# A change to a kernel

A Trainium2 kernel in Tile for eight cores. Each change is traced through the code before it is run; then its result is given, and at the end why.

## The inputs

From the reference program:

~~~python
D_MODEL = 2048
BATCH = 1
SEQ = 256
DEPTH = 2
CHUNK = 64
N_EVEN = (DEPTH + 1) // 2
N_ODD = DEPTH // 2
D_A = D_MODEL // 2
A_HEADS = 8
A_HEAD_DIM = D_A // A_HEADS
CONV_W = 4
LRU_C = 8.0
D_B = D_MODEL // 2
B_GROUPS = 8
B_GROUP_DIM = D_B // B_GROUPS
B_BLOCK = 128
C_HEADS = 8
C_HEAD_DIM = (D_MODEL // 2) // C_HEADS
D_C = C_HEADS * C_HEAD_DIM
SB_QBLOCK = 128
D_D = D_MODEL // 2
POOL_WINDOWS = (2, 4, 8, 16)
D_GROUPS = len(POOL_WINDOWS)
D_GROUP_DIM = D_D // D_GROUPS
D_FF = -(-8 * D_MODEL // (3 * 256)) * 256
ALPHA = (2 * DEPTH) ** 0.25
BETA = (8 * DEPTH) ** -0.25
EPS = 1e-5
kernel_name = "hybrid_rglru_gmlp_stickbreak_pool_deepnorm"
_first_inputs = setup_float32
_narrow_inputs = setup_float32
~~~

The reference program's inputs, by name, type and shape, before any split over the cores:

~~~text
x: bfloat16 [1, 256, 2048]
c: bfloat16 [1, 2048]
ada_w: bfloat16 [2, 2048, 12288]
ada_b: bfloat16 [2, 12288]
norm_g: bfloat16 [2, 2, 2048]
norm_b: bfloat16 [2, 2, 2048]
ffn_w_gate: bfloat16 [2, 2048, 5632]
ffn_w_up: bfloat16 [2, 2048, 5632]
ffn_w_down: bfloat16 [2, 5632, 2048]
ab_w_in: bfloat16 [1, 2048, 4096]
ab_conv_w: bfloat16 [1, 4, 1024]
ab_conv_b: bfloat16 [1, 1024]
ab_w_r: bfloat16 [1, 8, 128, 128]
ab_b_r: bfloat16 [1, 8, 128]
ab_w_i: bfloat16 [1, 8, 128, 128]
ab_b_i: bfloat16 [1, 8, 128]
ab_lambda: bfloat16 [1, 1024]
ab_vnorm_g: bfloat16 [1, 1024]
ab_vnorm_b: bfloat16 [1, 1024]
ab_w_s: bfloat16 [1, 8, 128, 128]
ab_b_s: bfloat16 [1, 8, 128]
ab_w_out: bfloat16 [1, 2048, 2048]
cd_w_in: bfloat16 [1, 2048, 4096]
cd_w_pool: bfloat16 [1, 4, 256, 256]
cd_pool_scale: bfloat16 [1, 1024]
cd_w_out: bfloat16 [1, 2048, 2048]
~~~

## The kernel

This version passes the check below.

~~~python
from concourse import mybir
import concourse.bass as bass
from concourse.masks import make_identity
BF = mybir.dt.bfloat16
F32 = mybir.dt.float32
ACT = mybir.ActivationFunctionType
OP = mybir.AluOpType
AX = mybir.AxisListType
ALL = ("core_a", "core_b", "hbm")
G8 = [list(range(8))]
H_Y0, H_R0, H_A0, H_A1, H_R1, H_Y1, H_R2 = 11, 17, 57, 64, 67, 83, 93
ALPHA = 4 ** 0.25
EPS = 1e-5
def input_shard_spec():
    return {
        "ffn_w_gate": (None, None, ALL),
        "ffn_w_up": (None, None, ALL),
        "ffn_w_down": (None, ALL, None),
        "ab_w_in": (None, ALL, None),
        "ab_w_out": (None, None, ALL),
        "cd_w_out": (None, None, ALL),
        "ab_w_r": (None, ALL, None, None),
        "ab_w_i": (None, ALL, None, None),
        "ab_b_r": (None, ALL, None),
        "ab_b_i": (None, ALL, None),
        "ab_lambda": (None, ALL),
        "ab_conv_w": (None, None, ALL),
        "ab_conv_b": (None, ALL),
        "ab_vnorm_g": (None, ALL),
        "ab_vnorm_b": (None, ALL),
        "ab_w_s": (None, ALL, None, None),
        "ab_b_s": (None, ALL, None),
        "norm_g": (None, None, ALL),
        "norm_b": (None, None, ALL),
    }
R_VG, R_VB, R_BS = 0, 32, 64
R_ADA, R_NG, R_NB, R_PS, R_CW, R_BR, R_BI, R_LAM, R_CB = 1, 33, 41, 65, 73, 77, 78, 79, 80
def kernel(tc, ins, outs):
    nc = tc.nc
    pid = nc.partition_id()
    with (
        tc.sbuf_pool(name="const", bufs=1) as cp,
        tc.sbuf_pool(name="wts", bufs=1) as wp,
        tc.sbuf_pool(name="acts", bufs=1) as ap,
        tc.sbuf_pool(name="scr", bufs=2) as sp,
        tc.psum_pool(name="mm", bufs=6) as pm,
        tc.psum_pool(name="aux", bufs=2) as pa,
        tc.manual_schedule(engines={mybir.EngineType.SP, mybir.EngineType.PE, mybir.EngineType.DVE, mybir.EngineType.Activation}),
    ):
        body(tc, nc, pid, ins, outs[0], cp, wp, ap, sp, pm, pa)
def body(tc, nc, pid, ins, out, cp, wp, ap, sp, pm, pa):
    V, S, T, P, SY = nc.vector, nc.scalar, nc.tensor, nc.gpsimd, nc.sync
    def mm():
        return pm.tile([128, 512], F32, name="mm")
    def aux(dt=F32):
        return pa.tile([128, 512 if dt == F32 else 1024], dt, name="aux", tag="aux")
    hist = []
    small, held = [], []
    def load(dst, src):
        i = SY.dma_start(out=dst, in_=src)
        for d_, s_ in small[:2] if len(hist) > 1 else ():
            SY.dma_start(out=d_, in_=s_)
            small.pop(0)
        n = 1
        for d in dst.shape:
            n *= d
        keep = 8 if len(hist) <= 20 else 3 if n > 170000 else 4
        if len(hist) >= keep:
            tc.add_manual_dep(
                i.ins, hist[-keep].ins.name,
                mybir.DependencyInfo(mybir.DependencyClass.Sync, mybir.DependencyReason.DATA),
                reason="keep few loads in flight")
        if held:
            tc.add_manual_dep(
                i.ins, held.pop().ins.name,
                mybir.DependencyInfo(mybir.DependencyClass.Sync, mybir.DependencyReason.DATA),
                reason="let an exchange go first")
        hist.append(i)
    W = {}
    QORD = (3, 0, 1, 2)
    def load_ada(l, t):
        v = ins["ada_w"][l].rearrange("(p k) (t n) -> p k t n", p=128, t=6)
        W["ada", l, t] = ts = []
        for h in range(2):
            t_ = wp.tile([128, 8, 256], BF, name="ada", bufs=6)
            ts.append(t_)
            for j in range(2):
                load(t_[:, 4 * j:4 * j + 4, :], v[:, 8 * h + 4 * j:8 * h + 4 * j + 4, t, bass.ds(pid * 256, 256)])
                yield
    def load_wout(l, name):
        v = ins[name][0].rearrange("(k p) n -> p k n", p=128)
        W["wout", l] = ts = []
        for h in range(4):
            t_ = wp.tile([128, 4, 256], BF, name="wout", bufs=4)
            ts.append(t_)
            load(t_[:], v[:, 4 * h:4 * h + 4, :])
            yield
    def load_gu(l):
        W["gu", l] = res = []
        for a, (c0, n) in enumerate(((0, 384), (384, 320))):
            res.append([[], []])
            for c in range(4):
                for h, nm in enumerate(("ffn_w_gate", "ffn_w_up")):
                    t_ = wp.tile([128, 4, n], BF, name=f"gu{a}", bufs=8)
                    res[-1][h].append(t_)
                    load(t_[:], ins[nm][l].rearrange("(k p) n -> p k n", p=128)[:, 4 * c:4 * c + 4, c0:c0 + n])
                    yield
    wd5 = wp.tile([128, 2048], BF, name="wd5")
    def load_wd(l):
        W["wd", l] = ws = []
        for k in range(6):
            n = 128 if k < 5 else 64
            t_ = wp.tile([128, 2048], BF, name="wd", bufs=5) if k < 5 else wd5
            ws.append(t_)
            for h in range(2):
                load(t_[0:n, h * 1024:(h + 1) * 1024], ins["ffn_w_down"][l][k * 128:k * 128 + n, h * 1024:(h + 1) * 1024])
                yield
    def load_win0():
        W["win", 0] = t_ = wp.tile([128, 2, 4096], BF, name="win")
        v = ins["ab_w_in"][0].rearrange("(k p) n -> p k n", p=128)
        for q in QORD:
            for h in range(2):
                c0 = q * 1024 + h * 512
                load(t_[:, :, c0:c0 + 512], v[:, :, c0:c0 + 512])
                yield
    def load_win1():
        W["win", 1] = t_ = wp.tile([128, 16, 512], BF, name="win1", tag="win")
        v = ins["cd_w_in"][0].rearrange("(k p) (t n) -> p k t n", p=128, t=4)
        for q in (1, 0, 2, 3):
            for h in range(4):
                load(t_[:, 4 * h:4 * h + 4, q * 128:(q + 1) * 128], v[:, 4 * h:4 * h + 4, q, bass.ds(pid * 128, 128)])
                yield
    def load_wpool():
        W["wpool"] = t_ = ap.tile([128, 4, 2, 256], BF, name="wpool", tag="wp", bufs=1)
        load(t_[:], ins["cd_w_pool"][0].rearrange("g (a p) e -> p g a e", p=128))
        yield
    def weights():
        for t in range(2):
            yield from load_ada(0, t)
        yield from load_win0()
        yield from load_ada(0, 2)
        yield from load_wout(0, "ab_w_out")
        yield from load_ada(0, 3)
        yield from load_ada(0, 4)
        yield from load_gu(0)
        yield from load_ada(0, 5)
        yield from load_wd(0)
        for l, t in ((1, 0), (1, 1)):
            yield from load_ada(l, t)
        yield from load_win1()
        yield from load_wout(1, "cd_w_out")
        yield from load_wpool()
        for t in range(2, 5):
            yield from load_ada(1, t)
        yield from load_gu(1)
        yield from load_ada(1, 5)
        yield from load_wd(1)
    stream = weights()
    count = [0]
    def pump(upto, hold=None):
        while count[0] < upto:
            next(stream, None)
            count[0] += 1
        if hold is not None and count[0] == upto:
            held.append(hold)
    idf = cp.tile([128, 128], F32, name="idf")
    make_identity(nc, idf[:])
    cc16 = cp.tile([128, 16], BF, name="cc16")
    S.dma_start(out=cc16[:], in_=ins["c"][0].rearrange("(p k) -> p k", p=128))
    xo = cp.tile([128, 2, 256], BF, name="xo")
    S.dma_start(out=xo[:], in_=ins["x"][0].rearrange("(t p) d -> p t d", p=128)[:, :, bass.ds(pid * 256, 256)])
    lamc = cp.tile([128, 1], BF, name="lamc")
    S.dma_start(out=lamc[:], in_=ins["ab_lambda"].rearrange("a p -> p a"))
    rowsa = cp.tile([128, 128], BF, name="rowsa")
    V.memset(rowsa[:], 0.0)
    rows = cp.tile([128, 128], BF, name="rows")
    V.memset(rows[:], 0.0)
    adab = ins["ada_b"].rearrange("l (t r) -> (l t) r", t=6)
    for j in range(2):
        S.dma_start(out=rowsa[12 * j:12 * j + 12, :], in_=adab[:, bass.ds(pid * 256 + j * 128, 128)])
    wri = cp.tile([128, 2, 128], BF, name="wri")
    wsr = cp.tile([128, 128], BF, name="wsr")
    small.extend((
        (rows[R_VG:R_VG + 1, :], ins["ab_vnorm_g"][:, :]),
        (rows[R_VB:R_VB + 1, :], ins["ab_vnorm_b"][:, :]),
        (rows[R_BS:R_BS + 1, :], ins["ab_b_s"][0]),
        (rows[R_NG:R_NG + 8, :], ins["norm_g"].rearrange("a b (j n) -> (a b j) n", j=2)),
        (rows[R_NB:R_NB + 8, :], ins["norm_b"].rearrange("a b (j n) -> (a b j) n", j=2)),
        (rows[R_PS:R_PS + 8, :], ins["cd_pool_scale"].rearrange("a (e n) -> (a e) n", e=8)),
        (rows[R_CW:R_CW + 4, :], ins["ab_conv_w"][0]),
        (rows[R_BR:R_BR + 1, :], ins["ab_b_r"][0]),
        (rows[R_BI:R_BI + 1, :], ins["ab_b_i"][0]),
        (rows[R_CB:R_CB + 1, :], ins["ab_conv_b"][:, :]),
        (wri[:, 0, :], ins["ab_w_r"][0, 0]),
        (wri[:, 1, :], ins["ab_w_i"][0, 0]),
        (wsr[:], ins["ab_w_s"][0, 0]),
    ))
    for _ in range(5):
        d_, s_ = small.pop(0)
        S.dma_start(out=d_, in_=s_)
    pump(16)
    win0 = W["win", 0]
    zs = [wp.tile([128, 8, 256], BF, name="zs", tag="wd", bufs=5) for _ in range(4)]
    idb = cp.tile([128, 128], BF, name="idb")
    V.tensor_copy(out=idb[:], in_=idf[:])
    th = sp.tile([128, 16], F32, name="thc", bufs=1)
    S.activation(out=th[:], in_=cc16[:], func=ACT.Tanh, scale=0.5)
    V.tensor_scalar(out=th[:], in0=th[:], scalar1=0.5, scalar2=0.5, op0=OP.mult, op1=OP.add)
    csil = cp.tile([128, 16], BF, name="csil")
    V.tensor_tensor(out=csil[:], in0=th[:], in1=cc16[:], op=OP.mult)
    la = cp.tile([128, 1], F32, name="la")
    S.activation(out=la[:], in_=lamc[:], func=ACT.Softplus, scale=-1.0)
    onf = cp.tile([128, 128], F32, name="onf")
    V.memset(onf[:], 1.0)
    warm = cp.tile([128, 1], F32, name="warm")
    S.activation(out=warm[:], in_=onf[:, 0:1], func=ACT.Gelu_apprx_tanh)
    onb = cp.tile([128, 1], BF, name="onb")
    V.memset(onb[:], 1.0)
    nhalf = cp.tile([128, 2], F32, name="nhalf")
    V.memset(nhalf[:], -0.5)
    px = pm.tile([128, 1024], BF, name="px", tag="mm")
    for j in range(2):
        for t in range(2):
            T.transpose(px[:, j * 256 + t * 128: j * 256 + t * 128 + 128], xo[:, t, j * 128:(j + 1) * 128], idb[:])
    ax = ap.tile([128, 2, 256], F32, name="ax", bufs=1)
    V.tensor_scalar(out=ax[:].rearrange("p a b -> p (a b)"), in0=px[:, 0:512], scalar1=ALPHA, scalar2=None, op0=OP.mult)
    adav = cp.tile([128, 2, 6, 2], F32, name="adav")
    def ada(l, t, fill=0):
        aw = W["ada", l, t]
        pz = aux()
        r0 = 6 * l + t
        T.matmul(pz[:, 0:2], lhsT=rowsa[:], rhs=idb[:, r0:r0 + 13:12], start=True, stop=True)
        for k in range(16):
            for j in range(2):
                T.matmul(pz[:, j:j + 1], lhsT=aw[k // 8][:, k % 8, j * 128:(j + 1) * 128], rhs=csil[:, k:k + 1],
                         start=False, stop=True, skip_group_check=True)
            if k in (7, 11) and fill:
                warmup(fill)
        V.tensor_copy(out=adav[:, l, t, :], in_=pz[:, 0:2])
    def warmup(n):
        pt = aux()
        for _ in range(n):
            T.matmul(pt[:], lhsT=idb[:], rhs=con["cdg"][:].rearrange("p a b -> p (a b)"), start=True, stop=True)
    def ng(l, s):
        return con["vecs"][:, R_NG + 4 * l + 2 * s:R_NG + 4 * l + 2 * s + 2]
    def nb(l, s):
        return con["vecs"][:, R_NB + 4 * l + 2 * s:R_NB + 4 * l + 2 * s + 2]
    def make_G(l, s):
        la_, t0 = (l, 3) if s == 0 else (l + 1, 0)
        gv = cp.tile([128, 3, 2], F32, name=f"gv{l}{s}")
        V.scalar_tensor_tensor(out=gv[:, 0, :], in0=adav[:, la_, t0 + 1, :], scalar=1.0, in1=ng(l, s), op0=OP.add, op1=OP.mult)
        V.scalar_tensor_tensor(out=gv[:, 1, :], in0=adav[:, la_, t0 + 1, :], scalar=1.0, in1=nb(l, s), op0=OP.add, op1=OP.mult)
        V.tensor_tensor(out=gv[:, 1, :], in0=gv[:, 1, :], in1=adav[:, la_, t0, :], op=OP.add)
        V.tensor_scalar(out=gv[:, 2, :], in0=gv[:, 0, :], scalar1=-1.0, scalar2=None, op0=OP.mult)
        return gv
    def gate1p(l, t):
        g = cp.tile([128, 2], F32, name=f"g1p{l}{t}")
        V.tensor_scalar(out=g[:], in0=adav[:, l, t, :], scalar1=1.0, scalar2=None, op0=OP.add)
        return g
    con, res = {}, {}
    def consts1():
        pv = aux(BF)
        T.transpose(pv[:, 0:128], rows[:], idb[:])
        vecs = cp.tile([128, 128], F32, name="vecs")
        V.tensor_copy(out=vecs[:], in_=pv[:, 0:128])
        pbc = aux()
        for i, r in enumerate((R_VG, R_VB, R_BS)):
            T.matmul(pbc[:, i * 128:(i + 1) * 128], lhsT=idb[:, r:r + 1].broadcast_to([128, 128]), rhs=rows[:], start=True, stop=True)
        vgb = cp.tile([128, 2, 128], BF, name="vgb")
        V.tensor_copy(out=vgb[:].rearrange("p a b -> p (a b)"), in_=pbc[:, 0:256])
        bsb = cp.tile([128, 128], F32, name="bsb")
        V.tensor_copy(out=bsb[:], in_=pbc[:, 256:384])
        pw = aux(BF)
        T.transpose(pw[:, 0:128], wsr[:], idb[:])
        wst = cp.tile([128, 128], BF, name="wst")
        V.tensor_copy(out=wst[:], in_=pw[:, 0:128])
        V.memset(wst[64:128, 0:64], 0.0)
        con.update(vecs=vecs, vgb=vgb, bsb=bsb, wst=wst)
    def consts2():
        vecs = con["vecs"]
        Kp = cp.tile([128, 2], F32, name="Kp")
        V.tensor_scalar(out=Kp[:, 0:1], in0=la[:], scalar1=4.0, scalar2=None, op0=OP.mult)
        V.tensor_scalar(out=Kp[:, 1:2], in0=la[:], scalar1=-4.0, scalar2=None, op0=OP.mult)
        hb = cp.tile([128, 2], F32, name="hb")
        V.tensor_scalar(out=hb[:], in0=vecs[:, R_BR:R_BR + 2], scalar1=0.5, scalar2=None, op0=OP.mult)
        cdg = cp.tile([128, 4, 128], BF, name="cdg")
        for j in range(4):
            V.tensor_scalar(out=cdg[:, j, :], in0=idb[:], scalar1=vecs[:, R_CW + j:R_CW + j + 1], scalar2=None, op0=OP.mult)
        ngb = cp.tile([128, 2, 8], F32, name="ngb")
        V.tensor_scalar(out=ngb[:, 0, :], in0=vecs[:, R_NG:R_NG + 8], scalar1=ALPHA, scalar2=None, op0=OP.mult)
        V.tensor_scalar(out=ngb[:, 1, :], in0=vecs[:, R_NB:R_NB + 8], scalar1=ALPHA, scalar2=None, op0=OP.mult)
        con.update(Kp=Kp, hb=hb, cdg=cdg, ngb=ngb)
    ada(0, 0)
    consts1()
    consts2()
    ada(0, 1, 1)
    sc1 = cp.tile([128, 2], F32, name="sc1")
    V.tensor_scalar(out=sc1[:], in0=adav[:, 0, 1, :], scalar1=1.0, scalar2=None, op0=OP.add)
    hT = ap.tile([128, 2, 256], BF, name="hT", tag="mb", bufs=1)
    for j in range(2):
        V.tensor_scalar(out=hT[:, j, :], in0=px[:, j * 256:(j + 1) * 256], scalar1=sc1[:, j:j + 1],
                        scalar2=adav[:, 0, 0, j:j + 1], op0=OP.mult, op1=OP.add)
    warmup(2)
    zr = [ap.tile([128, 2, 8, 256], BF, name="zr", tag="ev8", bufs=4) for _ in range(2)]
    mneg = cp.tile([128, 3, 128], BF, name="mneg")
    P.memset(mneg[:], 0.0)
    for b in (0, 2):
        P.affine_select(out=mneg[:, b, :], in_=mneg[:, b, :], pattern=[[1, 128]], compare_op=OP.is_gt, fill=-1e30,
                        base=0, channel_multiplier=-1)
    nu = cp.tile([128, 2, 128], F32, name="nu")
    P.memset(nu[:], -(128.0 ** 0.5))
    P.affine_select(out=nu[:, 0, :], in_=nu[:, 0, :], pattern=[[-1, 128]], compare_op=OP.is_ge, fill=0.0,
                    base=0, channel_multiplier=1)
    act5 = cp.tile([128, 256], BF, name="act5")
    P.memset(act5[64:128, :], 0.0)
    P.memset(wd5[64:128, :], 0.0)
    def stats_finish(rcv, n):
        tot = sp.tile([128, 4], F32, name="tot")
        V.tensor_reduce(out=tot[:], in_=rcv[:].rearrange("p r s -> p s r"), axis=AX.X, op=OP.add)
        mrs = sp.tile([128, 6], F32, name="mrs", bufs=2)
        V.tensor_scalar(out=mrs[:, 0:4], in0=tot[:], scalar1=1.0 / n, scalar2=None, op0=OP.mult)
        m2 = sp.tile([128, 2], F32, name="m2")
        V.tensor_tensor(out=m2[:], in0=mrs[:, 0:2], in1=mrs[:, 0:2], op=OP.mult)
        V.tensor_tensor(out=m2[:], in0=mrs[:, 2:4], in1=m2[:], op=OP.subtract)
        V.tensor_scalar(out=m2[:], in0=m2[:], scalar1=0.0, scalar2=EPS, op0=OP.max, op1=OP.add)
        P.tensor_tensor(out=mrs[:, 4:6], in0=m2[:], in1=nhalf[:], op=OP.pow)
        return mrs
    def residual_bufs():
        rcv = ap.tile([128, 2, 8, 258], BF, name="rcv", tag="ev8", bufs=4)
        ste = ap.tile([128, 8, 4], F32, name="ste", bufs=2)
        return rcv, ste
    def residual_norm(cc, sems, prs, ax, g1p, gvf, rcv, ste, hold):
        r = ap.tile([128, 2, 256], F32, name="r", bufs=1)
        snd = ap.tile([128, 2, 258], BF, name="snd", bufs=2)
        rb = ap.tile([128, 2, 2, 256], BF, name="rbf", bufs=1)
        for j in range(2):
            V.scalar_tensor_tensor(out=r[:, j, :], in0=prs(j), scalar=g1p[:, j:j + 1], in1=ax[:, j, :], op0=OP.mult, op1=OP.add)
            if j == 0:
                gv = gvf()
                for i, c in ((0, 2), (1, 1)):
                    V.tensor_copy(out=snd[:, :, 256 + i], in_=gv[:, c, :])
            S.activation(out=snd[:, j, 0:256], in_=r[:, j, :], func=ACT.Copy, scale=gv[:, 0, j:j + 1])
            i_ = cc.remote_dma_broadcast_einops(rcv[:, j], snd[:, j], remote_sem=sems[j], repeat="R p f -> S p R f")
            cc.wait_inc(sems[j], i_, acquire=[rcv[:, j]])
        e = stats_send(cc, sems[2], r, rb, ste)
        pump(16 + hold, e)
        return r
    def stats_send(cc, sem, r, rb, ste):
        st = ap.tile([128, 4], F32, name="st", bufs=2)
        pst = aux()
        for j in range(2):
            V.tensor_copy(out=rb[:, 0, j, :], in_=r[:, j, :])
            S.activation(out=rb[:, 1, j, :], in_=r[:, j, :], func=ACT.Square)
        for q in range(2):
            for t in range(2):
                for j in range(2):
                    T.matmul(pst[:, 2 * q + t:2 * q + t + 1], lhsT=rb[:, q, j, t * 128:(t + 1) * 128], rhs=onb[:, 0:1],
                             start=j == 0, stop=j == 1)
        e = V.tensor_copy(out=st[:], in_=pst[:, 0:4])
        i_ = cc.remote_dma_broadcast_einops(ste[:], st[:], remote_sem=sem, repeat="R p f -> S p R f")
        cc.wait_inc(sem, i_, acquire=[ste[:]])
        return e
    def stats_bcast(ste):
        mrs = res["mrs"] = stats_finish(ste, 2048)
        mb = ap.tile([128, 2, 256], F32, name="mb", tag="mb", bufs=1)
        for q in range(2):
            pb = aux()
            for t in range(2):
                T.matmul(pb[:, t * 128:(t + 1) * 128], lhsT=mrs[:, 4 * q + t:4 * q + t + 1].broadcast_to([128, 128]), rhs=idf[:], start=True, stop=True)
            if q == 0:
                V.tensor_copy(out=mb[:, 0, :], in_=pb[:, 0:256])
            else:
                S.activation(out=mb[:, 1, :], in_=pb[:, 0:256], func=ACT.Copy)
        return mb
    def next_ax(r, mb, l, s, eng=V):
        ax = ap.tile([128, 2, 256], F32, name="ax", bufs=1)
        eng.tensor_tensor(out=ax[:], in0=r[:], in1=mb[:, 0:1, :].broadcast_to([128, 2, 256]), op=OP.subtract)
        eng.tensor_tensor(out=ax[:], in0=ax[:], in1=mb[:, 1:2, :].broadcast_to([128, 2, 256]), op=OP.mult)
        for j in range(2):
            c = 4 * l + 2 * s + j
            eng.tensor_scalar(out=ax[:, j, :], in0=ax[:, j, :], scalar1=ngb[:, 0, c:c + 1], scalar2=ngb[:, 1, c:c + 1],
                            op0=OP.mult, op1=OP.add)
        return ax
    def ln_tile(ps, mb, a=0, b=128, shift=0, eng=None):
        z1 = sp.tile([128, 256], F32, name="z1", bufs=2)
        V.scalar_tensor_tensor(out=z1[a:b, :], in0=mb[a:b, 0, :], scalar=ps[a:b, 256:257], in1=ps[a:b, 0:256], op0=OP.mult, op1=OP.add)
        z2 = sp.tile([128, 256], F32, name="z2", bufs=2)
        (eng or V).tensor_tensor(out=z2[a - shift:b - shift, :], in0=z1[a:b, :], in1=mb[a:b, 1, :], op=OP.mult)
        return z2
    def half_k(pt, w, rcv, j):
        for R in range(8):
            T.matmul(pt[:, 0:258], lhsT=w(2 * R + j), rhs=rcv[:, j, R, :], start=(j == 0 and R == 0), stop=(j == 1 and R == 7))
    def ffn_hidden(rcv, ste, gu):
        act = ap.tile([128, 5, 256], BF, name="act", bufs=1)
        gl = ap.tile([128, 16, 128], BF, name="gl", tag="gl", bufs=1)
        def wsl(h, m):
            return lambda k: gu[m // 3][h][k // 4][:, k % 4, (m % 3) * 128:(m % 3) * 128 + 128]
        def epilogue(m, pg, pu, mb):
            bc = sp.tile([128, 2], F32, name="bc", bufs=3)
            S.activation(out=bc[:, 0:1], in_=pg[:, 257:258], func=ACT.Copy)
            S.activation(out=bc[:, 1:2], in_=pu[:, 257:258], func=ACT.Copy)
            zu = ln_tile(pu, mb, eng=P)
            zg = ln_tile(pg, mb)
            sg = sp.tile([128, 256], F32, name="sg", bufs=1)
            S.activation(out=sg[:], in_=zg[:], func=ACT.Silu, bias=bc[:, 0:1])
            V.scalar_tensor_tensor(out=act[:, m, :], in0=zu[:], scalar=bc[:, 1:2], in1=sg[:], op0=OP.add, op1=OP.mult)
        first = [mm() for _ in range(6)]
        for n, (c, j) in enumerate(((0, 0), (1, 0), (0, 1), (1, 1), (2, 0), (2, 1), (3, 0), (3, 1))):
            if c == 3 and j == 1:
                continue
            for i in range(6):
                w = wsl(i % 2, i // 2)
                ks = (4 * c + j, 4 * c + 2 + j) if c < 3 else (12, 14, 13, 15)
                for k in ks:
                    T.matmul(first[i][:, 0:258], lhsT=w(k), rhs=rcv[:, k % 2, k // 2, :], start=k == 0, stop=k == 15)
            if n == 3:
                mb = stats_bcast(ste)
        for m in range(3):
            epilogue(m, first[2 * m], first[2 * m + 1], mb)
        for c in range(4):
            for h in range(2):
                V.tensor_copy(out=gl[:, 4 * c:4 * c + 4, h * 64:(h + 1) * 64], in_=gu[1][h][c][:, :, 256:320])
        for m in range(3, 5):
            pts = [mm(), mm()]
            for h in range(2):
                for j in range(2):
                    half_k(pts[h], wsl(h, m), rcv, j)
            epilogue(m, pts[0], pts[1], mb)
        pt = mm()
        for j in range(2):
            half_k(pt, lambda k: gl[:, k, :], rcv, j)
        bc = sp.tile([128, 2], F32, name="bc", bufs=3)
        S.activation(out=bc[0:64, 0:1], in_=pt[0:64, 257:258], func=ACT.Copy)
        S.activation(out=bc[0:64, 1:2], in_=pt[64:128, 257:258], func=ACT.Copy)
        zg = ln_tile(pt, mb, 0, 64)
        sg = sp.tile([128, 256], F32, name="sg", bufs=1)
        S.activation(out=sg[0:64, :], in_=zg[0:64, :], func=ACT.Silu, bias=bc[0:64, 0:1])
        zu = ln_tile(pt, mb, 64, 128, 64)
        V.scalar_tensor_tensor(out=act5[0:64, :], in0=zu[0:64, :], scalar=bc[0:64, 1:2], in1=sg[0:64, :], op0=OP.add, op1=OP.mult)
        return act, mb
    def ffn_bufs():
        snd2 = ap.tile([128, 2, 8, 256], BF, name="snd2", tag="ev8", bufs=4)
        rc2 = ap.tile([128, 2, 8, 256], BF, name="rc2", tag="ev8", bufs=4)
        return snd2, rc2
    def ffn_down(cc, sems, act, wd, snd2, rc2, gap, mid, holds=(None, None)):
        def part(pd, dt_, ks):
            for k in ks:
                T.matmul(pd[:, 0:256], lhsT=wd[k][:, dt_ * 128:(dt_ + 1) * 128], rhs=act[:, k, :] if k < 5 else act5[:],
                         start=k == 0, stop=k == 5)
        def evac(pd, j, s_):
            if s_ % 2 == 0:
                return V.tensor_copy(out=snd2[:, j, s_, :], in_=pd[:, 0:256])
            return S.activation(out=snd2[:, j, s_, :], in_=pd[:, 0:256], func=ACT.Copy)
        for j in range(2):
            s0 = 0
            if j == 0:
                s0 = 5
                pds = [mm() for _ in range(s0)]
                for s_ in range(s0):
                    part(pds[s_], 2 * s_, range(5))
                gap()
                for s_ in range(s0):
                    part(pds[s_], 2 * s_, (5,))
                    evac(pds[s_], 0, s_)
            for s_ in range(s0, 8):
                pd = mm()
                part(pd, 2 * s_ + j, range(6))
                e = evac(pd, j, s_)
            if holds[j]:
                pump(16 + holds[j], e)
            i_ = cc.remote_dma_broadcast_einops(rc2[:, j], snd2[:, j], remote_sem=sems[j], rearrange="R p S f -> S p R f")
            cc.wait_inc(sems[j], i_, acquire=[rc2[:, j]])
            if j == 0:
                mid()
        def prs(j):
            pr = mm()
            for R in range(8):
                T.matmul(pr[:, 0:256], lhsT=idb[:], rhs=rc2[:, j, R, :], start=R == 0, stop=R == 7)
            return pr[:, 0:256]
        return prs
    def out_proj(yev, qs, wks, late=lambda: None):
        pts = [mm(), mm()]
        for i, q in enumerate(qs):
            for j in range(2):
                if i == 1 and j == 1:
                    late()
                for R in range(8):
                    T.matmul(pts[j][:, 0:256], lhsT=wks(q, R, j), rhs=yev[q][:, R, :], start=i == 0 and R == 0, stop=i == 1 and R == 7)
        return lambda j: pts[j][:, 0:256]
    def zin(i):
        return zr[i // 2][:, i % 2]
    vse = ap.tile([128, 8, 4], F32, name="vse")
    ycol = ap.tile([128, 2, 256], BF, name="ycol", bufs=2)
    yev = [ap.tile([128, 8, 256], BF, name="yev0", tag=g, bufs=1) for g in ("gl", "wp")]
    rcv, ste = residual_bufs()
    with tc.collective(replica_groups=G8, shared_outs=[zr[0][:], zr[1][:], vse[:], yev[0][:], yev[1][:], rcv[:], ste[:]], sems=8) as cc:
        for i, q in enumerate(QORD):
            a, b = i // 2, i % 2
            for s2 in range(4):
                ps = mm()
                for h in range(2):
                    c0 = q * 1024 + (2 * s2 + h) * 128
                    for j in range(2):
                        T.matmul(ps[:, h * 256:(h + 1) * 256], lhsT=win0[:, j, c0:c0 + 128], rhs=hT[:, j, :], start=j == 0, stop=j == 1)
                dst = zs[i][:, 2 * s2:2 * s2 + 2, :].rearrange("p a b -> p (a b)")
                if s2 % 2 == 0:
                    V.tensor_copy(out=dst, in_=ps[:])
                else:
                    e = S.activation(out=dst, in_=ps[:], func=ACT.Copy)
            if i:
                pump(15 + i, e)
            i_ = cc.remote_dma_broadcast_einops(zr[a][:, b], zs[i][:], remote_sem=cc.sems[min(i, 2)], rearrange="R p S f -> S p R f")
            if i < 2:
                cc.wait_inc(cc.sems[i], i_, acquire=[zr[a][:, b]])
            elif i == 3:
                cc.wait_inc(cc.sems[2], 2 * i_, acquire=[zr[a][:]])
        vecs, vgb, bsb, wst, Kp, hb, cdg, ngb = (con[n] for n in ("vecs", "vgb", "bsb", "wst", "Kp", "hb", "cdg", "ngb"))
        pvb = mm()
        for t in range(2):
            for R in range(8):
                T.matmul(pvb[:, t * 128:(t + 1) * 128], lhsT=zin(0)[:, R, t * 128:(t + 1) * 128], rhs=idb[:], start=R == 0, stop=R == 7)
        vg = ap.tile([128, 2, 128], F32, name="vg")
        vst = ap.tile([128, 4], F32, name="vst")
        for t in range(2):
            S.activation(out=vg[:, t, :], in_=pvb[:, t * 128:(t + 1) * 128], func=ACT.Gelu_apprx_tanh, accum_out=vst[:, t:t + 1])
        for t in range(2):
            vsq = sp.tile([128, 128], F32, name="vsq", bufs=1)
            e = V.scalar_tensor_tensor(out=vsq[:], in0=vg[:, t, :], scalar=1.0, in1=vg[:, t, :], op0=OP.mult, op1=OP.mult,
                                       accum_out=vst[:, 2 + t:3 + t])
        pump(16 + 3, e)
        i_ = cc.remote_dma_broadcast_einops(vse[:], vst[:], remote_sem=cc.sems[3], repeat="R p f -> S p R f")
        cc.wait_inc(cc.sems[3], i_, acquire=[vse[:]])
        S.activation(out=warm[:], in_=onf[:, 0:1], func=ACT.Exp)
        pxa = mm()
        for R in range(8):
            T.matmul(pxa[:, 0:256], lhsT=idb[:], rhs=zin(1)[:, R, :], start=R == 0, stop=R == 7)
        xap = ap.tile([128, 260], BF, name="xap", tag="mg")
        V.memset(xap[:, 0:4], 0.0)
        V.tensor_copy(out=xap[:, 4:260], in_=pxa[:, 0:256])
        pcv = aux()
        for j in range(4):
            T.matmul(pcv[:, 0:256], lhsT=cdg[:, j, :], rhs=xap[:, 1 + j:257 + j], start=j == 0, stop=j == 3)
        xc = ap.tile([128, 256], BF, name="xc")
        V.tensor_scalar(out=xc[:], in0=pcv[:, 0:256], scalar1=vecs[:, R_CB:R_CB + 1], scalar2=None, op0=OP.add)
        pri = aux()
        for q in range(2):
            T.matmul(pri[:, q * 256:(q + 1) * 256], lhsT=wri[:, q, :], rhs=xc[:], start=True, stop=True)
        tri = ap.tile([128, 2, 256], F32, name="tri", tag="ma")
        for q in range(2):
            S.activation(out=tri[:, q, :], in_=pri[:, q * 256:(q + 1) * 256], func=ACT.Tanh, scale=0.5, bias=hb[:, q:q + 1])
        Tt = ap.tile([128, 256], F32, name="Tt", tag="mc")
        S.activation(out=Tt[:], in_=tri[:, 0, :], func=ACT.Tanh, scale=Kp[:, 0:1], bias=Kp[:, 0:1])
        ix = sp.tile([128, 256], F32, name="ix", bufs=1)
        V.scalar_tensor_tensor(out=ix[:], in0=tri[:, 1, :], scalar=1.0, in1=xc[:], op0=OP.add, op1=OP.mult)
        av = sp.tile([128, 256], F32, name="av", bufs=1)
        S.activation(out=av[:], in_=tri[:, 0, :], func=ACT.Exp, scale=Kp[:, 1:2], bias=Kp[:, 1:2])
        qd = sp.tile([128, 256], F32, name="qd", bufs=1)
        V.tensor_tensor(out=qd[:], in0=av[:], in1=av[:], op=OP.mult)
        V.scalar_tensor_tensor(out=qd[:], in0=qd[:], scalar=1.0, in1=Tt[:], op0=OP.add, op1=OP.mult)
        S.activation(out=qd[:], in_=qd[:], func=ACT.Sqrt, scale=0.25)
        pga, pub = mm(), mm()
        for i, pt in ((3, pub), (2, pga)):
            for R in range(8):
                T.matmul(pt[:, 0:256], lhsT=idb[:], rhs=zin(i)[:, R, :], start=R == 0, stop=R == 7)
        gub = ap.tile([128, 256], F32, name="gub", tag="me")
        S.activation(out=gub[:], in_=pub[:, 0:256], func=ACT.Gelu_apprx_tanh)
        gga = ap.tile([128, 256], F32, name="gga", tag="md")
        S.activation(out=gga[:], in_=pga[:, 0:256], func=ACT.Gelu_apprx_tanh)
        mrs = stats_finish(vse, 1024)
        vn = ap.tile([128, 2, 128], BF, name="vn")
        for t in range(2):
            V.tensor_scalar(out=vn[:, t, :], in0=vg[:, t, :], scalar1=mrs[:, t:t + 1], scalar2=mrs[:, 4 + t:5 + t],
                            op0=OP.subtract, op1=OP.mult)
        V.tensor_tensor(out=vn[:], in0=vn[:], in1=vgb[:, 0:1, :].broadcast_to([128, 2, 128]), op=OP.mult)
        V.tensor_tensor(out=vn[:], in0=vn[:], in1=vgb[:, 1:2, :].broadcast_to([128, 2, 128]), op=OP.add)
        V.tensor_tensor(out=ix[:], in0=ix[:], in1=qd[:], op=OP.mult)
        hs = sp.tile([128, 256], F32, name="hs", bufs=1)
        V.tensor_tensor_scan(out=hs[:], data0=av[:], data1=ix[:], initial=0.0, op0=OP.mult, op1=OP.add)
        psv = aux()
        for t in range(2):
            T.matmul(psv[:, t * 128:(t + 1) * 128], lhsT=vn[:, t, :], rhs=wst[:], start=True, stop=True)
        sv = sp.tile([128, 2, 128], F32, name="sv", tag="qd", bufs=1)
        V.tensor_tensor(out=sv[:], in0=psv[:, 0:256].rearrange("p (a b) -> p a b", a=2),
                        in1=bsb[:].unsqueeze(1).broadcast_to([128, 2, 128]), op=OP.add)
        V.tensor_tensor(out=ycol[:, 1, :], in0=sv[:].rearrange("p a b -> p (a b)"), in1=gub[:], op=OP.mult)
        e = V.tensor_tensor(out=ycol[:, 0, :], in0=hs[:], in1=gga[:], op=OP.mult)
        pump(16 + H_Y0, e)
        for q in (1, 0):
            i_ = cc.remote_dma_broadcast_einops(yev[q][:], ycol[:, q, :], remote_sem=cc.sems[4], repeat="R p f -> S p R f")
        cc.wait_inc(cc.sems[4], 2 * i_, acquire=[yev[0][:], yev[1][:]])
        pump(16 + 16)
        warmup(6)
        ada(0, 2)
        g1p = gate1p(0, 2)
        ada(0, 3)
        gs = []
        def late0():
            ada(0, 4)
            gs.append(make_G(0, 0))
        prs = out_proj(yev, (1, 0), lambda q, R, j: W["wout", 0][2 * q + R // 4][:, R % 4, j * 128:(j + 1) * 128], late0)
        r = residual_norm(cc, cc.sems[5:8], prs, ax, g1p, lambda: gs[0], rcv, ste, H_R0)
    wtab = cp.tile([128, 8], F32, name="wtab")
    for g in range(4):
        P.memset(wtab[:, 2 * g:2 * g + 2], float(2 << g))
    wsel = cp.tile([128, 1], F32, name="wsel")
    V.tensor_copy(out=wsel[:], in_=wtab[:, bass.ds(pid, 1)])
    tms = sp.tile([128, 256], F32, name="tms", tag="z1", bufs=2)
    P.iota(tms[:], pattern=[[1, 256]], base=0, channel_multiplier=-1, allow_small_or_imprecise_dtypes=True)
    icn = sp.tile([128, 256], F32, name="icn", tag="z2", bufs=2)
    P.iota(icn[:], pattern=[[1, 256]], base=1, channel_multiplier=0, allow_small_or_imprecise_dtypes=True)
    V.tensor_scalar(out=icn[:], in0=icn[:], scalar1=wsel[:, 0:1], scalar2=None, op0=OP.min)
    V.reciprocal(out=icn[:], in_=icn[:])
    bge = sp.tile([128, 256], F32, name="bge", tag="z2", bufs=2)
    V.tensor_scalar(out=bge[:], in0=tms[:], scalar1=0.0, scalar2=None, op0=OP.is_ge)
    V.scalar_tensor_tensor(out=bge[:], in0=tms[:], scalar=wsel[:, 0:1], in1=bge[:], op0=OP.is_lt, op1=OP.mult)
    band = cp.tile([128, 384], BF, name="band")
    bnf = sp.tile([128, 256], F32, name="bnf", tag="z1", bufs=2)
    V.tensor_tensor(out=bnf[:], in0=bge[:], in1=icn[:], op=OP.mult)
    V.tensor_tensor(out=band[:, 0:128], in0=bnf[:, 0:128], in1=idf[:], op=OP.subtract)
    V.tensor_copy(out=band[:, 128:256], in_=bnf[:, 128:256])
    V.tensor_tensor(out=bnf[:, 0:128], in0=bge[:, 0:128], in1=icn[:, 128:256], op=OP.mult)
    V.tensor_tensor(out=band[:, 256:384], in0=bnf[:, 0:128], in1=idf[:], op=OP.subtract)
    snd2, rc2 = ffn_bufs()
    pump(16 + 32)
    act, mb = ffn_hidden(rcv, ste, W["gu", 0])
    def gap0():
        ada(0, 5)
        res["g1p"] = gate1p(0, 5)
    def between0():
        res["ax"] = next_ax(r, mb, 0, 0)
    def g01():
        ada(1, 0)
        ada(1, 1)
        warmup(2)
        return make_G(0, 1)
    wf = ap.tile([128, 8, 256], BF, name="wf", tag="gl", bufs=1)
    wgt = {}
    def fold_t(g):
        wgt[g] = sp.tile([128, 2, 2, 128], BF, name="wgt", bufs=2)
        pt = aux(BF)
        for e in range(2):
            for a in range(2):
                T.transpose(pt[:, e * 256 + a * 128:e * 256 + a * 128 + 128], W["wpool"][:, g, a, e * 128:(e + 1) * 128], idb[:])
        for e in range(2):
            V.tensor_scalar(out=wgt[g][:, e].rearrange("p a b -> p (a b)"), in0=pt[:, e * 256:(e + 1) * 256],
                            scalar1=vecs[:, R_PS + 2 * g + e:R_PS + 2 * g + e + 1], scalar2=None, op0=OP.mult)
    def fold_m(g):
        pt = mm()
        for a in range(2):
            for e in range(2):
                T.matmul(pt[:, a * 256:(a + 1) * 256], lhsT=wgt[g][:, e, a, :], rhs=W["wout", 1][2 + g // 2][:, (2 * g + e) % 4, :], start=e == 0, stop=e == 1)
        S.activation(out=wf[:, 2 * g:2 * g + 2, :].rearrange("p a b -> p (a b)"), in_=pt[:], func=ACT.Copy)
    def fold(gs):
        pump(16 + 77)
        fold_t(gs[0])
        for g in gs:
            if g < gs[-1]:
                fold_t(g + 1)
            fold_m(g)
    pump(16 + 56)
    rcv, ste = residual_bufs()
    with tc.collective(replica_groups=G8, shared_outs=[rc2[:], rcv[:], ste[:]], sems=5) as cc:
        prs = ffn_down(cc, cc.sems[0:2], act, W["wd", 0], snd2, rc2, gap0, between0, (H_A0, H_A1))
        r = residual_norm(cc, cc.sems[2:5], prs, res["ax"], res["g1p"], g01, rcv, ste, H_R1)
    pump(16 + 77)
    def zw(q):
        return lambda k: W["win", 1][:, k, q * 128:(q + 1) * 128]
    rcv0, ste0 = rcv, ste
    ycol = ap.tile([128, 2, 256], BF, name="ycol", bufs=2)
    yev = ap.tile([128, 2, 8, 256], BF, name="yev", tag="ev8", bufs=4)
    rcv, ste = residual_bufs()
    with tc.collective(replica_groups=G8, shared_outs=[yev[:], rcv[:], ste[:]], sems=5) as cc:
        zz = mm()
        T.matmul(zz[:, 0:384], lhsT=idb[:], rhs=mneg[:].rearrange("p a b -> p (a b)"), start=True, stop=True)
        pk, pq, pvv, pp = mm(), mm(), mm(), mm()
        warm = sp.tile([128, 1], F32, name="warm", bufs=1)
        S.activation(out=warm[:], in_=onf[:, 0:1], func=ACT.Softplus)
        for j in range(2):
            half_k(pk, zw(1), rcv0, j)
            half_k(pq, zw(0), rcv0, j)
        bkq = sp.tile([128, 2], F32, name="bc", bufs=3)
        for i, pt in ((0, pk), (1, pq)):
            S.activation(out=bkq[:, i:i + 1], in_=pt[:, 257:258], func=ACT.Copy)
        mb = stats_bcast(ste0)
        sc = 128 ** -0.5
        z1s = [sp.tile([128, 256], F32, name="z1", bufs=2) for _ in range(2)]
        for i, pt in ((0, pk), (1, pq)):
            V.scalar_tensor_tensor(out=z1s[i][:], in0=mb[:, 0, :], scalar=pt[:, 256:257], in1=pt[:, 0:256], op0=OP.mult, op1=OP.add)
        kqT = ap.tile([128, 2, 256], BF, name="kqT")
        for i in range(2):
            z2 = sp.tile([128, 256], F32, name="z2", bufs=2)
            V.tensor_tensor(out=z2[:], in0=z1s[i][:], in1=mb[:, 1, :], op=OP.mult)
            S.activation(out=kqT[:, i, :], in_=z2[:], func=ACT.Identity, bias=bkq[:, i:i + 1])
        for j in range(2):
            half_k(pvv, zw(2), rcv0, j)
        def finish(ps, name):
            z = ln_tile(ps, mb)
            o = ap.tile([128, 256], BF, name=name)
            V.tensor_scalar(out=o[:], in0=z[:], scalar1=ps[:, 257:258], scalar2=None, op0=OP.add)
            return o
        pvt = ap.tile([128, 2, 2, 128], BF, name="pvt")
        def to_tok(i, src):
            ptr = aux(BF)
            for t in range(2):
                T.transpose(ptr[:, t * 128:t * 128 + 128], src[:, t * 128:(t + 1) * 128], idb[:])
            V.tensor_copy(out=pvt[:, i].rearrange("p b c -> p (b c)"), in_=ptr[:, 0:256])
        T.matmul(zz[:, 0:256], lhsT=kqT[:, 0, 0:128], rhs=kqT[:, 1, :], start=False, stop=True, skip_group_check=True)
        T.matmul(zz[:, 256:384], lhsT=kqT[:, 0, 128:256], rhs=kqT[:, 1, 128:256], start=False, stop=True, skip_group_check=True)
        spm = ap.tile([128, 384], F32, name="spm")
        S.activation(out=spm[:], in_=zz[:, 0:384], func=ACT.Softplus, scale=sc)
        vT = finish(pvv, "vT")
        half_k(pp, zw(3), rcv0, 0)
        T.matmul(zz[:, 0:256], lhsT=nu[:, 0, :], rhs=spm[:, 0:256], start=False, stop=True, skip_group_check=True)
        T.matmul(zz[:, 128:256], lhsT=nu[:, 1, :], rhs=spm[:, 256:384], start=False, stop=True, skip_group_check=True)
        T.matmul(zz[:, 256:384], lhsT=nu[:, 0, :], rhs=spm[:, 256:384], start=False, stop=True, skip_group_check=True)
        wT = ap.tile([128, 384], BF, name="wT", tag="me")
        S.activation(out=wT[:], in_=zz[:, 0:384], func=ACT.Exp, scale=sc)
        half_k(pp, zw(3), rcv0, 1)
        to_tok(1, vT)
        pT = finish(pp, "pT")
        pav = mm()
        T.matmul(pav[:, 0:128], lhsT=pvt[:, 1, 0, :], rhs=wT[:, 0:128], start=True, stop=True)
        T.matmul(pav[:, 128:256], lhsT=pvt[:, 1, 0, :], rhs=wT[:, 128:256], start=True, stop=False)
        T.matmul(pav[:, 128:256], lhsT=pvt[:, 1, 1, :], rhs=wT[:, 256:384], start=False, stop=True)
        S.activation(out=ycol[:, 0, :], in_=pav[:, 0:256], func=ACT.Copy)
        i_ = cc.remote_dma_broadcast_einops(yev[:, 0], ycol[:, 0, :], remote_sem=cc.sems[0], repeat="R p f -> S p R f")
        cc.wait_inc(cc.sems[0], i_, acquire=[yev[:, 0]])
        to_tok(0, pT)
        ppl = mm()
        T.matmul(ppl[:, 0:128], lhsT=pvt[:, 0, 0, :], rhs=band[:, 0:128], start=True, stop=True)
        T.matmul(ppl[:, 128:256], lhsT=pvt[:, 0, 0, :], rhs=band[:, 128:256], start=True, stop=False)
        T.matmul(ppl[:, 128:256], lhsT=pvt[:, 0, 1, :], rhs=band[:, 256:384], start=False, stop=True)
        e = V.tensor_copy(out=ycol[:, 1, :], in_=ppl[:, 0:256])
        pump(16 + H_Y1, e)
        i_ = cc.remote_dma_broadcast_einops(yev[:, 1], ycol[:, 1, :], remote_sem=cc.sems[1], repeat="R p f -> S p R f")
        cc.wait_inc(cc.sems[1], i_, acquire=[yev[:, 1]])
        pump(16 + 89)
        fold((0, 1, 2, 3))
        ax = next_ax(r, mb, 0, 1, P)
        ada(1, 2)
        g1p = gate1p(1, 2)
        prs = out_proj([yev[:, 0], yev[:, 1]], (0, 1), lambda q, R, j: wf[:, R, j * 128:(j + 1) * 128] if q else W["wout", 1][R // 4][:, R % 4, j * 128:(j + 1) * 128])
        def g10():
            ada(1, 3)
            ada(1, 4)
            return make_G(1, 0)
        r = residual_norm(cc, cc.sems[2:5], prs, ax, g1p, g10, rcv, ste, H_R2)
    snd2, rc2 = ffn_bufs()
    pump(16 + 121)
    for nm_, c0, f, tags in (("na", 4, ALPHA, ("av", "ix")), ("gb", 6, 1.0, ("hs", "qd"))):
        pgb = aux()
        for i, c in enumerate((R_NG + c0, R_NG + c0 + 1, R_NB + c0, R_NB + c0 + 1)):
            T.matmul(pgb[:, i * 128:(i + 1) * 128], lhsT=idb[:, c:c + 1].broadcast_to([128, 128]), rhs=rows[:], start=True, stop=True)
        res[nm_] = tl = [sp.tile([128, 256], F32, name=nm_, tag=g, bufs=1) for g in tags]
        for i in range(2):
            S.activation(out=tl[i][:], in_=pgb[:, i * 256:(i + 1) * 256], func=ACT.Copy, scale=f)
    pax = aux()
    for t in range(2):
        for j in range(2):
            T.transpose(pax[:, t * 256 + j * 128:t * 256 + j * 128 + 128], r[:, j, t * 128:(t + 1) * 128], idf[:])
    res["rt"] = ap.tile([128, 2, 256], F32, name="axt", tag="rbf", bufs=1)
    S.activation(out=res["rt"][:].rearrange("p a b -> p (a b)"), in_=pax[:], func=ACT.Copy)
    warmup(3)
    act, mb = ffn_hidden(rcv, ste, W["gu", 1])
    def gap1():
        ada(1, 5)
        g1p = gate1p(1, 5)
        pgr = aux()
        for j in range(2):
            T.matmul(pgr[:, j * 128:(j + 1) * 128], lhsT=g1p[:, j:j + 1].broadcast_to([128, 128]), rhs=idf[:], start=True, stop=True)
        gr = ap.tile([128, 256], F32, name="gr", tag="mc")
        S.activation(out=gr[:], in_=pgr[:, 0:256], func=ACT.Copy)
        res["gr"] = gr
    def between1():
        axt, na, mrs = res["rt"], res["na"], res["mrs"]
        for t in range(2):
            P.tensor_scalar(out=axt[:, t, :], in0=axt[:, t, :], scalar1=mrs[:, t:t + 1], scalar2=mrs[:, 4 + t:5 + t], op0=OP.subtract, op1=OP.mult)
        for i, op in ((0, OP.mult), (1, OP.add)):
            P.tensor_tensor(out=axt[:], in0=axt[:], in1=na[i][:].unsqueeze(1).broadcast_to([128, 2, 256]), op=op)
        res["axt"] = axt
    ste = ap.tile([128, 8, 4], F32, name="ste", bufs=2)
    oev = ap.tile([128, 2, 8, 256], BF, name="oev", tag="ev8", bufs=4)
    with tc.collective(replica_groups=G8, shared_outs=[rc2[:], ste[:], oev[:]], sems=5) as cc:
        ffn_down(cc, cc.sems[0:2], act, W["wd", 1], snd2, rc2, gap1, between1)
        gb, axt, gr = res["gb"], res["axt"], res["gr"]
        st = ap.tile([128, 8], F32, name="st8", bufs=1)
        rt = ap.tile([128, 2, 256], F32, name="rt", tag="r", bufs=1)
        rg = ap.tile([128, 2, 256], F32, name="rg", tag="mb", bufs=1)
        for j in range(2):
            po = mm()
            jj = slice(j * 128, j * 128 + 128)
            for t in range(2):
                for R in range(8):
                    T.matmul(po[:, t * 128:(t + 1) * 128], lhsT=rc2[:, j, R, t * 128:(t + 1) * 128], rhs=idb[:], start=R == 0, stop=R == 7)
                x1 = sp.tile([128, 128], F32, name="x1", tag="z1", bufs=2)
                V.tensor_tensor(out=x1[:], in0=po[:, t * 128:(t + 1) * 128], in1=gr[:, jj], op=OP.mult)
                V.scalar_tensor_tensor(out=rt[:, t, jj], in0=x1[:], scalar=1.0, in1=axt[:, t, jj], op0=OP.mult, op1=OP.add,
                                       accum_out=st[:, 2 * j + t:2 * j + t + 1])
                sq = sp.tile([128, 128], F32, name="sq", tag="z2", bufs=2)
                S.activation(out=sq[:], in_=rt[:, t, jj], func=ACT.Square, accum_out=st[:, 4 + 2 * j + t:5 + 2 * j + t])
        st4 = ap.tile([128, 4], F32, name="st", bufs=2)
        V.tensor_tensor(out=st4[:].rearrange("p (q t) -> p q t", q=2), in0=st[:].rearrange("p (q j t) -> p q j t", q=2, j=2)[:, :, 0, :],
                        in1=st[:].rearrange("p (q j t) -> p q j t", q=2, j=2)[:, :, 1, :], op=OP.add)
        st = st4
        i_ = cc.remote_dma_broadcast_einops(ste[:], st[:], remote_sem=cc.sems[2], repeat="R p f -> S p R f")
        cc.wait_inc(cc.sems[2], i_, acquire=[ste[:]])
        for t in range(2):
            V.tensor_tensor(out=rg[:, t, :], in0=rt[:, t, :], in1=gb[0][:], op=OP.mult)
        mrs = stats_finish(ste, 2048)
        nm = sp.tile([128, 2], F32, name="nm")
        V.scalar_tensor_tensor(out=nm[:], in0=mrs[:, 0:2], scalar=-1.0, in1=mrs[:, 4:6], op0=OP.mult, op1=OP.mult)
        ot = ap.tile([128, 2, 256], BF, name="ot", tag="me")
        for t in range(2):
            z1 = sp.tile([128, 256], F32, name="z1", bufs=2)
            V.scalar_tensor_tensor(out=z1[:], in0=gb[0][:], scalar=nm[:, t:t + 1], in1=gb[1][:], op0=OP.mult, op1=OP.add)
            V.scalar_tensor_tensor(out=ot[:, t, :], in0=rg[:, t, :], scalar=mrs[:, 4 + t:5 + t], in1=z1[:], op0=OP.mult, op1=OP.add)
            i_ = cc.remote_dma_broadcast_einops(oev[:, t], ot[:, t], remote_sem=cc.sems[3 + t], repeat="R p f -> S p R f")
            cc.wait_inc(cc.sems[3 + t], i_, acquire=[oev[:, t]])
        for t in range(2):
            SY.dma_start(out=out[0, t * 128:(t + 1) * 128, :].rearrange("p (r n) -> p r n", r=8), in_=oev[:, t])
~~~

## The check

Each version is built for the chip and then run in the instruction-level simulator with its race detector on. The run must end, and the outputs must be finite and agree with the reference within bounds. A version can fail by a data race, a semaphore race, a deadlock, NaN or inf, wrong values, a read of memory that it has not written, or a refusal by the build. The simulator fills memory that was never written with NaN and refuses most reads of bytes that still belong to an earlier tile. Tile gives a tile its slot at its first write; tiles of one tag take their slots in the order in which the code first writes them, while other ready work may be reordered; a deadlock over slots is found when the kernel is built.

## Change 1, to the kernel above

~~~diff
--- before.py
+++ after.py
@@ -58,8 +58,8 @@
     small, held = [], []
     def load(dst, src):
         i = SY.dma_start(out=dst, in_=src)
-        for d_, s_ in small[:2] if len(hist) > 1 else ():
-            SY.dma_start(out=d_, in_=s_)
+        if hist and small:
+            SY.dma_start(out=small[0][0], in_=small[0][1])
             small.pop(0)
         n = 1
         for d in dst.shape:
@@ -240,7 +240,7 @@
     def warmup(n):
         pt = aux()
         for _ in range(n):
-            T.matmul(pt[:], lhsT=idb[:], rhs=con["cdg"][:].rearrange("p a b -> p (a b)"), start=True, stop=True)
+            T.matmul(pt[:], lhsT=idb[:], rhs=idb[:].unsqueeze(1).broadcast_to([128, 4, 128]), start=True, stop=True)
     def ng(l, s):
         return con["vecs"][:, R_NG + 4 * l + 2 * s:R_NG + 4 * l + 2 * s + 2]
     def nb(l, s):
@@ -291,8 +291,6 @@
         V.tensor_scalar(out=ngb[:, 1, :], in0=vecs[:, R_NB:R_NB + 8], scalar1=ALPHA, scalar2=None, op0=OP.mult)
         con.update(Kp=Kp, hb=hb, cdg=cdg, ngb=ngb)
     ada(0, 0)
-    consts1()
-    consts2()
     ada(0, 1, 1)
     sc1 = cp.tile([128, 2], F32, name="sc1")
     V.tensor_scalar(out=sc1[:], in0=adav[:, 0, 1, :], scalar1=1.0, scalar2=None, op0=OP.add)
@@ -300,7 +298,7 @@
     for j in range(2):
         V.tensor_scalar(out=hT[:, j, :], in0=px[:, j * 256:(j + 1) * 256], scalar1=sc1[:, j:j + 1],
                         scalar2=adav[:, 0, 0, j:j + 1], op0=OP.mult, op1=OP.add)
-    warmup(2)
+    consts1()
     zr = [ap.tile([128, 2, 8, 256], BF, name="zr", tag="ev8", bufs=4) for _ in range(2)]
     mneg = cp.tile([128, 3, 128], BF, name="mneg")
     P.memset(mneg[:], 0.0)
@@ -509,6 +507,8 @@
                     e = S.activation(out=dst, in_=ps[:], func=ACT.Copy)
             if i:
                 pump(15 + i, e)
+            else:
+                consts2()
             i_ = cc.remote_dma_broadcast_einops(zr[a][:, b], zs[i][:], remote_sem=cc.sems[min(i, 2)], rearrange="R p S f -> S p R f")
             if i < 2:
                 cc.wait_inc(cc.sems[i], i_, acquire=[zr[a][:, b]])
@@ -542,6 +542,7 @@
             T.matmul(pcv[:, 0:256], lhsT=cdg[:, j, :], rhs=xap[:, 1 + j:257 + j], start=j == 0, stop=j == 3)
         xc = ap.tile([128, 256], BF, name="xc")
         V.tensor_scalar(out=xc[:], in0=pcv[:, 0:256], scalar1=vecs[:, R_CB:R_CB + 1], scalar2=None, op0=OP.add)
+        mrs = stats_finish(vse, 1024)
         pri = aux()
         for q in range(2):
             T.matmul(pri[:, q * 256:(q + 1) * 256], lhsT=wri[:, q, :], rhs=xc[:], start=True, stop=True)
@@ -566,7 +567,6 @@
         S.activation(out=gub[:], in_=pub[:, 0:256], func=ACT.Gelu_apprx_tanh)
         gga = ap.tile([128, 256], F32, name="gga", tag="md")
         S.activation(out=gga[:], in_=pga[:, 0:256], func=ACT.Gelu_apprx_tanh)
-        mrs = stats_finish(vse, 1024)
         vn = ap.tile([128, 2, 128], BF, name="vn")
         for t in range(2):
             V.tensor_scalar(out=vn[:, t, :], in0=vg[:, t, :], scalar1=mrs[:, t:t + 1], scalar2=mrs[:, 4 + t:5 + t],
~~~

### Trace

1. The diff, in order.
 - `load`: one `small` transfer per load once `hist` is non-empty, in place of two once `len(hist) > 1`. Touches `rows`, `wri`, `wsr` on the SP queue.
 - `warmup`: the moving operand becomes `idb` viewed as [128, 4, 128] with step 0, in place of flattened `cdg`. Output `pt[:]`, tag aux.
 - `consts1()` and `consts2()` leave the place between `ada(0, 0)` and `ada(0, 1, 1)`.
 - `warmup(2)` after `hT` gives way to `consts1()`.
 - `consts2()` runs in the `else` of `if i:`, inside the first collective.
 - `stats_finish(vse, 1024)` moves from after `gga` to after `xc`.

2. Do all small transfers still get issued before their readers? `small` is extended with 13 entries and the loop of five pops five, leaving eight: norm_b or later down to `wsr`. Counting: VG, VB, BS, NG, NB go on the Activation queue; PS, CW, BR, BI, CB, two `wri` and `wsr` remain. `pump(16)` makes 16 loads (4 for ada 0, 4 for ada 1, 8 for win0). Load 1 sees an empty `hist`; load 2 issues PS, load 5 issues BI, load 9 issues `wsr`. The list is empty from load 10 on, and `if hist and small` guards the index. `consts1` is traced after `pump(16)`, so its transposes of `rows` and `wsr` depend on writes already recorded.

3. Can those loads stall on compute? `keep` is 8 early on, so by that rule load 9 waits for load 1 only. The ada tiles take four of six slots, win has its own. No load among the first 16 waits on PE or DVE.

4. Is the new `warmup` operand legal? `idb` is bf16 in SBUF, written by `V.tensor_copy(out=idb[:], in_=idf[:])` ahead of any warmup. The pattern is partition step one row, then [0, 4], [1, 128]: dim 0 alone carries partitions, as the Trainium skill's SBUF page demands, and 4 × 128 = 512 columns fp32 is one 2 KiB bank, within the PSUM limit. The output is written [128, 512] against a three-dimensional view. Element counts agree; whether the builder also compares ranks is not printed. This remains a small open risk.

5. Does `ada(0, 1, 1)` still find aux slots? `pz` holds one of two slots through k = 15. At k = 7 a `pt` takes the other; it has no reader, so its matmul is its last access. At k = 11 a second `pt` takes that freed slot, slots coming from a free pool. The `pz` of `ada(0, 0)` is freed by its `adav` copy, which waits on nothing later. The warmup no longer reads `con["cdg"]`, which at this point does not exist, so the move raises no missing key.

6. `consts1` at its new place: `pv`, `pbc`, `pw` need three aux tiles over two slots. PE issues the `pv` transpose, the three `pbc` matmuls, then the `pw` transpose, which waits for the `vecs` copy. DVE's order is `hT`, `vecs`, `vgb`, `bsb`, `wst`. The `vecs` copy needs only `pv`, so no cycle. `px` is read by `hT` just before; it sits in tag mm, which `consts1` does not use.

7. `consts2` at i = 0: it reads `con["vecs"]` (filled in step 6), `la` and `idb`, all on DVE or Activation results issued earlier. It holds no PSUM. The four `ps` tiles of this trip are already issued and evacuated. Does anything read its products earlier? `hb`, `cdg`, `Kp`, `ngb` are unpacked after the loop by `vecs, vgb, bsb, ... = (con[n] ...)`; `ng` and `nb` are first called in `late0`. Trips i = 1, 2, 3 still do `pump(16)`, `pump(17)`, `pump(18)` with `e`; trip 0 never used `e`.

8. `stats_finish` earlier: DVE reads `vse` right after `xc`. The covering wait is `cc.wait_inc(cc.sems[3], i_, acquire=[vse[:]])`, traced before `pxa`, so the read follows it. Could DVE in order block the exchange? `vst` is made by Activation's `accum_out` and DVE's `vsq`, both ahead; each core sends before this read, and the send needs no later DVE work. `pow` on gpsimd waits for `m2` only, made after the exchange arrives. No circle across cores.

9. Slots for `tot`, `mrs`, `m2` (two each): no other user is written between old and new places. `mrs` is read by `vn`, after `pow`; the name is not rebound between. `pcv` is read by `xc` before the stall, and `pri` gets the other of the two aux slots.

10. Weighing: values are unchanged, warmup results are never read, and every moved reader follows its writers. The riskiest new access is the early read of `vse`, closed by the `wait_inc` on `sems[3]`; the remaining doubt is the three-dimensional matmul operand at build. A pass is forecast.

Verdict before the run: it passes the check (chance of passing: 87 in 100).

### Result

The version passed the check.

## Why change 1 passed

A near version deadlocked:

~~~text
concourse.bass_interp.DeadlockException: Deadlock detected!
Tile Tt_510 (needed by I-511, InstActivation from kernel.py::555) is waiting for a slot of tag 'mc' of pool 'acts' (bufs=1); all of that tag's slots are held by wrm_180.
If the tiles on a line above must be live at the same time, raise bufs= for their tag or give some of them another tag.
Core 0, ins I-515, InstActivation from kernel.py::559 deadlocked waiting for instruction I-511, InstActivation from kernel.py::555 to start in instruction I-515
Core 0, ins I-517, InstTensorTensor from kernel.py::561 deadlocked waiting for instruction I-515, InstActivation from kernel.py::559 to complete in instruction I-517
[cut]
~~~

From that version to this one:

~~~diff
--- before.py
+++ after.py
@@ -203,6 +203,4 @@
     zs = [wp.tile([128, 8, 256], BF, name="zs", tag="wd", bufs=5) for _ in range(4)]
     idb = cp.tile([128, 128], BF, name="idb")
-    wrm = ap.tile([128, 512], BF, name="wrm", tag="mc")
-    P.memset(wrm[:], 0.0)
     V.tensor_copy(out=idb[:], in_=idf[:])
     th = sp.tile([128, 16], F32, name="thc", bufs=1)
@@ -243,5 +241,5 @@
         pt = aux()
         for _ in range(n):
-            T.matmul(pt[:], lhsT=idb[:], rhs=wrm[:], start=True, stop=True)
+            T.matmul(pt[:], lhsT=idb[:], rhs=idb[:].unsqueeze(1).broadcast_to([128, 4, 128]), start=True, stop=True)
     def ng(l, s):
         return con["vecs"][:, R_NG + 4 * l + 2 * s:R_NG + 4 * l + 2 * s + 2]
~~~

The place most easily broken is the new `warmup` operand. `consts2()` now comes after `ada(0, 1, 1)`, whose `warmup(1)` runs at k = 7 and k = 11, so `con["cdg"]` does not exist yet and another operand is needed.

The passing version reads `idb[:].unsqueeze(1).broadcast_to([128, 4, 128])`. `idb` is written before any warmup and sits in pool `const` under its own name as tag, so no other tile ever waits for its slot.

The near version differs only here. It made `wrm` in pool `acts` (`bufs=1`) under `tag="mc"`, the tag of `Tt`. `warmup` is still called after `Tt` is written: `warmup(6)`, the one in `g01`, and `warmup(3)`. The slot is therefore held until the last of them. `warmup(3)` stands behind `out_proj` matmuls that need `yev`, whose data descends from `Tt` through `qd`, `ix` and `hs`. The message names the pair: `Tt_510` waits for tag 'mc', held by `wrm_180`. The rule comes from the message and code: a slot returns only after its tile's last access.

The earlier `vse` read is kept right by `acquire=[vse[:]]`, which makes this core's later reads wait.

The trace in hindsight. Steps 4 and 5 decided it: `idb` is written first, and the missing `cdg` is no longer read. Step 4 left unsaid which slot `idb` holds and for how long, which is the point the near version failed on.

Step 2 has one false phrase, "norm_b or later down to `wsr`": the loop of five takes VG, VB, BS, NG and NB, so the remaining eight begin with PS, as its next sentence lists. Its loads 2, 5 and 9 recount correctly. Step 3's last sentence is too strong: the transfers PS, CW, BR, BI and CB on the SP queue write `rows` and so wait for DVE's `V.memset(rows[:], 0.0)`, and from load 3 on the loads stand behind them in that queue. This does no harm, since that memset waits for no load.

The open doubt of step 4, the three-dimensional operand against a two-dimensional output, is settled for the builder and simulator; a chip run is not run. The forecast took that acceptance on trust; no other step rested on a guess.

To carry over. When a helper called throughout a kernel gets a new operand, check that the operand's tile exists before the first call, and that no tile of the same tag must be written before the last call unless the tag's `bufs=` leaves it another slot.
